# A change to a kernel

A Trainium2 kernel in raw Bass. Each change is traced through the code before it is run; then its result is given, and at the end why.

## The inputs

From the reference program:

~~~python
D_MODEL = 1024
BATCH = 1
SEQ = 256
DEPTH = 2
N_HEADS = 16
HEAD_DIM = D_MODEL // N_HEADS
D_FF = ((8 * D_MODEL // 3 + 127) // 128) * 128
CONV_WIDTH = 3
CHUNK = 64
Q_BLOCK = 128
N_A_LAYERS = DEPTH // 2
N_B_LAYERS = DEPTH - N_A_LAYERS
RMS_EPS = 1e-6
FORGET_BIAS = 3.0
N_MIXERS = 2
N_ATTN_LAYERS = (DEPTH + 1) // 2
N_REC_LAYERS = DEPTH // 2
HEAD_DIM_2 = 64
N_HEADS_2 = D_MODEL // HEAD_DIM_2
N_KV_HEADS = 2
GROUP = N_HEADS_2 // N_KV_HEADS
ATTN_WIDTH = N_HEADS_2 * HEAD_DIM_2
KV_WIDTH = N_KV_HEADS * HEAD_DIM_2
ATTN_IN = 2 * ATTN_WIDTH + 2 * KV_WIDTH
WINDOW = 128
ATTN_BLOCK = 128
ROPE_THETA = 500000.0
ROPE_DIM = HEAD_DIM_2 // 4
REC_HEADS = 8
REC_KEY_DIM = 128
REC_VALUE_DIM = D_MODEL // REC_HEADS
FORGET_DIM = REC_HEADS * REC_KEY_DIM
REC_WIDTH = REC_HEADS * REC_VALUE_DIM
REC_IN = 2 * FORGET_DIM + 2 * REC_WIDTH
REC_CHUNK = 32
NORM_EPS = 1e-6
_drawn_inputs = setup_inputs
def setup_inputs(seed=0):
    out = dict(first_inputs(seed))
    for name, value in second_inputs(seed + 1).items():
        if name != "x":
            out[name + "_2"] = value
    return out
def setup_inputs(seed=0):
    import zlib
    import numpy as np
    out = dict(_drawn_inputs(seed))
    spreads = {}
    factors = {'pre_norm_w_2': 3.141,
     'post_norm_w_2': 4.831,
     'attn_sinks_2': 5.254,
     'rec_lb_logits_2': 2.802,
     'rec_gnorm_w_2': 27.207,
     'attn_b_out_2': 8.0}
    for name, (base, spread) in spreads.items():
        noise = np.random.default_rng([zlib.crc32(name.encode()), seed]).standard_normal(out[name].shape)
        drawn = base * np.exp(spread * noise) if base else spread * noise
        out[name] = __import__('jax').numpy.asarray(drawn.astype(out[name].dtype))
    for name, factor in factors.items():
        out[name] = (out[name] * factor).astype(out[name].dtype)
    return out
~~~

## The kernel

This version passes the check below. Parts that the changes do not touch are left out, as marked.

~~~python
from contextlib import ExitStack
import numpy as np
import concourse.bass as bass
from concourse import mybir
F32 = mybir.dt.float32
F32R = mybir.dt.float32r
BF16 = mybir.dt.bfloat16
I32 = mybir.dt.int32
I8 = mybir.dt.int8
ALU = mybir.AluOpType
ACT = mybir.ActivationFunctionType
AX = mybir.AxisListType
P = 128
D = 1024
T = 256
TT = T // P
KT = D // P
H = 16
DH = D // H
FF = 2816
NJ = FF // 256
KVW = 128
REC_H = 8
EPS = 1e-6
QSCALE = DH ** -0.5
# ... lines 26 to 39 left out
U0, E0 = {}, {}
V_FREED, S_FREED = [], []
_u = _v = _s = 0
for _name, _kind, _n in PLAN:
    U0[_name], E0[_name] = _u, len(V_FREED)
    _u += UNITS_OF[_kind] * _n
    if _kind != "o":
        for _c in range(_n):
# ... lines 48 to 51 left out
            S_FREED.append(_s)
# ... lines 53 to 60 left out
def build(nc, stream, first, pvec, post_g, x_in, wf, bf, b_in, b_out, sinks, gnorm, pos, out):
    with ExitStack() as ctx:
        def sb(name, shape, dt=F32):
            return ctx.enter_context(nc.sbuf_tensor(name, shape, dt))
        def sem(name):
            return ctx.enter_context(nc.semaphore(name))
# ... lines 67 to 70 left out
        xT_hi, xT_lo = xT[:, :, 0, :], xT[:, :, 1, :]
# ... lines 72 to 75 left out
        qT = sb("qT", [P, KT, T])
        kT = sb("kT", [P, KT, T])
        vt = sb("vt", [P, TT, D])
# ... lines 79 to 110 left out
        psC = ctx.enter_context(nc.psum_tensor("psC", [P, 4, 512], F32))
        psD = ctx.enter_context(nc.psum_tensor("psD", [P, 4, 512], F32))
        psD_rows = psD[:, :, :].rearrange("p (t b) n -> p t (b n)", t=TT)
# ... lines 114 to 127 left out
        lo_done = sem("lo_done")
        unit_done = sem("unit_done")
        chunk_freed_v = sem("chunk_freed_v")
        chunk_freed_s = sem("chunk_freed_s")
# ... lines 132 to 166 left out
        sz = {n: sem(f"stick_{n}") for n in ("logit", "ln", "kept", "cleared", "split", "later", "exp", "prob", "out", "ohi", "olo")}
        sm = [{n: sem(f"{s}_{n}") for n in ("logit", "max", "exp", "norm", "turned", "pT", "out", "ohi", "olo") + more}
# ... lines 169 to 175 left out
                                            "picked", "copied", "gate", "o", "osq", "sums", "omean", "oscale", "scaled", "gated", "turned", "ohi", "olo")}
        stored = sem("stored")
        block = ctx.enter_context(nc.Block())
        def region(at, n):
            return arena[:, at:at + n]
# ... lines 181 to 187 stand in the diff
        flat = [xT[:, 4 * i:4 * i + 4].rearrange("p k i t -> p (k i t)") for i in range(2)]
        def up_bank(e, a):
            return (2 * (e % 2) + 2 + a) % 4
        st_khi, st_klo = ([heads2(o[:, :, :].rearrange("p k t -> p (k t)")[:, 5 * T:8 * T])] * 6
                          + [heads2(x[:, 768 * i:768 * i + 768]) for i in range(2)] for o, x in zip((oT_hi, oT_lo), flat))
        wf_sb = region(4608, KT * H).rearrange("p (k n) -> p k n", k=KT)
        wf_hi, wf_lo = (wf_r[:, i, :].rearrange("p (k n) -> p k n", k=KT) for i in range(2))
        ftmp = arena[0:H, 9984:10752].rearrange("p (i t) -> p i t", t=T)
        f_bias = region(3840, 384 * H).rearrange("p (h n) -> p h n", h=H)
        f_rows = nc.dram_tensor("f_rows", (H, T), F32, kind="Internal").ap()
        cv = region(0, 2048).rearrange("p (b g a t) -> p b g a t", b=2, g=2, a=2)
        ge = region(2048, 1024).rearrange("p (b n) -> p b n", b=2)
        gf = region(3072, 512)
        xs = region(3584, 1024).rearrange("p (g a t) -> p g a t", g=2, a=2)
        x_low = region(9344, 1024).rearrange("p (g a t) -> p g a t", g=2, a=2)
        qk_tok = region(2304, 2304).rearrange("p (t w) -> p t w", t=TT)
        kdup = region(4608, 512).rearrange("p (t g r d) -> p t g r d", t=TT, g=2, r=2)
        rtmp = region(5120, 1152).rearrange("p (i n d) -> p i n d", i=4, d=ROPE_HALF)
        bin_bc = region(6272, 1280)
# ... lines 207 to 209 left out
        gate_th = region(10112, 512).rearrange("p (a t) -> p a t", a=2)
        gated_t = region(10624, 512).rearrange("p (b n) -> p b n", b=2)
        half_bz = region(11136, KT)
        neg_sink = region(11144, H)
        keep_f = region(0, 2048)
        kk = region(2048, 2048)
        X = [region(4096, 2048), region(6144, 2048)]
        sc_diag = region(8192, 2048)
        sc_cross = region(10240, 1024)
# ... lines 219 to 225 left out
        cross_banks = psD[:, 2:4, :]
# ... lines 227 to 230 left out
        def window_out(p):
            return psD[:, 2 * (p % 2):2 * (p % 2) + 2, 384:512]
        def group_out(w, g):
            return psD[:, 0, :] if g == 3 else psC[:, ((3, 1, 2), (1, 3, 2))[w][g], :]
        def stick_unit(g, part):
# ... lines 236 to 241 stand in the diff
            return 3 * (g // 2) + g % 2
        def turned_bank(tt, b):
            return psC[:, 2 * ((E0["rec_z"] + b) % 2) + tt, :]
        def col(name, i=0, n=1):
            return pv[:, PV[name] + i:PV[name] + i + n]
        def bank(e, b):
            return psC[:, 2 * (e % 2) + b, :]
# ... lines 249 to 262 left out
        def o_bank(i, tt, c):
            if i in (0, 2, 4):
                return psC[:, 2 * tt + 1 - c, :]
            return psD[:, 2 * tt + c, :]
        def xpart(n, b):
            if n % 2:
                return psD[:, b, :]
            return psC[:, 2 * ((E_FIRST[n] + 1) % 2) + b, :] if b < 2 else psD[:, b - 2, :]
# ... lines 271 to 276 left out
        def kv_tile(k, tt):
            return (xpart(4, tt) if k < 4 else psD[:, tt, :])[:, P * (k % 4):P * (k % 4) + P]
# ... lines 279 to 281 left out
        def spread_bank(n):
            return psD[:, 0 if n % 2 else 3, 0:T]
# ... lines 284 to 294 left out
        def _(sp):
            for q in range(4):
                sp.dma_start(early[:, q, :], first[q]).then_inc(early_loaded[q], 16)
# ... lines 298 to 321 left out
        def _(pool):
# ... lines 323 to 327 left out
            def keep(view, op, fill, base, pattern, mult):
                return nc.gpsimd.affine_select(out=view, in_=view, compare_op=op, fill=fill, base=base,
                                               pattern=pattern, channel_multiplier=mult)
# ... lines 331 to 334 left out
            keep(ident_b[:, :], ALU.not_equal, 1.0, 0, [[-1, P]], 1).then_inc(first_consts, 1)
            keep(neg_tri[:, :], ALU.is_ge, 0.0, 0, [[-1, P]], 1).then_inc(first_consts, 1)
# ... lines 337 to 348 left out
            keep(mask_level[:, 0, :], ALU.not_equal, 1.0, 0, [[-1, P]], 1).then_inc(consts_pool, 1)
            for a in (0, 256):
                keep(mask_window[:, a:a + P], ALU.is_ge, NEG, 0, [[-1, P]], 1).then_inc(consts_pool, 1)
            keep(mask_window[:, P:2 * P], ALU.is_gt, NEG, 0, [[1, P]], -1).then_inc(consts_pool, 1)
            def clear_sums(p):
                pool.wait_ge(sz["kept"], p + 1)
                for a in (0, 2 * P):
                    ins = keep(st_soft[p % 2][:, :, a:a + P], ALU.is_gt, 0.0, 0, [[0, 2], [1, P]], -1)
                ins.then_inc(sz["cleared"], 1)
# ... lines 358 to 364 stand in the diff
                clear_sums(2 * g + 1)
                clear_probs(2 * g)
                clear_probs(2 * g + 1)
            clear_group(0)
            for li, m in enumerate(LEVELS):
                half = level_view(mask_level[:, li + 1, :], m)[:, :, 1, :]
                keep(half, ALU.is_ge, 0.0, 0, [[-2 * m, P // (2 * m)], [0, m]], 1).then_inc(pool_step, 1)
# ... lines 372 to 374 left out
            for li, m in enumerate(LEVELS):
                half = level_view(mask_level[:, li + 1, :], m)[:, :, 1, :]
                keep(half, ALU.is_ge, 0.0, m - 1, [[2 * m, P // (2 * m)], [0, m]], -1).then_inc(consts_pool, 1)
# ... lines 378 to 395 left out
            def forget_bias():
# ... lines 397 to 402 left out
                for g in range(4):
# ... lines 404 to 407 left out
                    keep(f_bias[:, heads_, 2 * P:384], ALU.is_ge, NEG, 0, [[0, 4], [-1, P]], 1).then_inc(forget["masked"], 1)
# ... lines 409 to 430 left out
        def _(act):
# ... lines 432 to 477 left out
            def first_pre():
                for b in range(4):
                    act.wait_ge(early_loaded[b], 16)
                    for i in range(2):
                        k = 2 * b + i
                        ins = nc.scalar.activation(xT_hi[:, k, :], early[:, b, T * i:T * i + T], ACT.Copy, scale=col("sb_pre", k))
# ... lines 484 to 488 left out
            def pre(n, gain):
                for b in range(4):
# ... lines 491 to 494 left out
                    for k in (2 * b, 2 * b + 1):
                        act.wait_ge(xT_turned, bank_turned(n, k))
                        rows = slice(P if n % 2 and k == 0 else 0, T)
                        ins = nc.scalar.activation((oT_hi if n == 2 else xT_hi)[:, k, rows], xtile(n, k)[:, rows], ACT.Copy,
# ... lines 499 to 514 left out
            def first_tile_early(n, gain):
                act.wait_ge(xT_turned, KT * TT * (n - 1) + KT)
                nc.scalar.activation(xT_hi[:, 0, 0:P], xtile(n, 0)[:, 0:P], ACT.Copy, scale=col(gain, 0)).then_inc(early_x, 1)
                pre_square(n, 0, 0)
            def kv_x(tt):
                for k in range(KT):
                    if k % 4 == 0:
                        act.wait_ge(xT_turned, KT * TT * 3 + KT * tt + k + 4)
                    ins = nc.scalar.activation(xT_hi[:, k, tt * P:tt * P + P], kv_tile(k, tt), ACT.Copy, scale=col("at_pre", k))
# ... lines 524 to 529 left out
            def keys_x(b):
                act.wait_ge(xT_lo_done, xt_base(2) + b + 1)
                for k in (2 * b, 2 * b + 1):
                    ins = nc.scalar.activation(xT_hi[:, k, :], xpart(2, b)[:, (k % 2) * T:(k % 2) * T + T], ACT.Copy, scale=col("kv", k))
# ... lines 534 to 540 left out
            def evac(name, c, dst, n):
                chunk_wait(name, c)
                act.wait_ge(row_scale, TT * n + 2)
                nc.scalar.activation(dst, bank(E0[name] + c, 1), ACT.Copy, scale=st[:, 2 * n, 4, 1:2]).then_inc(chunk_freed_s, 1)
            def rec_values(c):
                chunk_wait("rec_i", c)
                act.wait_ge(row_scale, TT * 5 + 2)
                for tt in range(TT):
                    ins = nc.scalar.activation(vt[:, tt, 512 * c:512 * c + 512], bank(E0["rec_i"] + c, tt), ACT.Copy,
                                               scale=st[:, 10, 4, tt:tt + 1])
                ins.then_inc(chunk_freed_s, 1)
            def conv_ffn(layer):
                f, u0, e0 = ffn[layer], U0[f"ffn{layer}"], E0[f"ffn{layer}"]
# ... lines 554 to 564 left out
                def lower(j, up_done):
                    for g in range(2):
                        at = up_bank(e0, 2 * g)
# ... lines 568 to 601 left out
                with act.Fori(0, (NJ - 5) // 2) as i:
                    for par in range(2):
                        j = 2 * i + (3 + par)
                        def split(k):
                            first = u0 + 3 * (3 + par) + k
                            split_hi(first + 6 * i, first % HL, first % RAW, i * (6 // RAW) + whole_loads(first), False)
# ... lines 608 to 617 left out
            def stick():
                s = sz
                u0 = U0["sb_qk0"]
                def soft(p):
                    act.wait_ge(s["logit"], p + 1)
                    if p >= 2:
                        act.wait_ge(s["split"], p - 1)
                    part = st_soft[p % 2]
                    settle(nc.scalar.activation(part, psD[:, 2 * (p % 2):2 * (p % 2) + 2, 0:384], ACT.Abs))
                    settle(nc.scalar.activation(part, part, ACT.Exp, scale=-1.0))
# ... lines 628 to 636 stand in the diff
                def values_evac(i):
                    e = E0[f"sb_v{i}"]
                    act.wait_ge(unit_done, u0 + 6 * i + 6)
                    act.wait_ge(row_scale, TT)
                    for tt in range(TT):
                        ins = nc.scalar.activation(vt[:, tt, 512 * i:512 * i + 512], bank(e, tt), ACT.Copy, scale=st[:, 0, 4, tt:tt + 1])
# ... lines 643 to 655 stand in the diff
                        split_to(u0 + 3 * g + 7)
                    probs(2 * g + 1)
                    split_to(u0 + 3 * g + 8)
                out_hi(3)
            def pair_exps(w, p):
                s = sm[w]
                act.wait_ge(s["max"], p + 1)
                for r in range(2):
                    i = 2 * p + r
                    for q, (a, b) in enumerate(((0, P), (P, 384))):
                        part = pair_p[p % 3][:, r, a:b]
                        ins = nc.scalar.activation(part, part, ACT.Exp, bias=nmx[:, w, i, q:q + 1], accum_out=sums[:, w, i, q:q + 1])
                if w:
                    pair = esink[:, 2 * p:2 * p + 2, :]
                    ins = nc.scalar.activation(pair, pair, ACT.Exp)
                ins.then_inc(s["exp"], 1)
            def probs_turned(w, p):
# ... lines 673 to 676 left out
                nc.scalar.activation(pair_pT[w][p % 2], psD[:, 2 * (p % 2):2 * (p % 2) + 2, 0:384], ACT.Copy).then_inc(s["pT"], 1)
            def fox():
                s = sm[0]
                u0 = U0["fox_k0"]
                def out_hi(g):
                    act.wait_ge(s["out"], g + 1)
                    nc.scalar.activation(oT_hi[:, 2 * g:2 * g + 2, :].rearrange("p k t -> p (k t)"), group_out(1, g), ACT.Copy).then_inc(s["ohi"], 1)
                def values_evac(i):
# ... lines 685 to 687 left out
                    for tt in range(TT):
                        ins = nc.scalar.activation(vt[:, tt, 512 * i:512 * i + 512], bank(e, tt), ACT.Copy, scale=st[:, 4, 4, tt:tt + 1])
                    ins.then_inc(chunk_freed_s, 1)
                for g in range(4):
                    if g == 2:
                        out_hi(1)
# ... lines 694 to 697 left out
                    if g % 2:
                        out_hi(g - 1)
# ... lines 700 to 703 left out
                out_hi(3)
            def window():
# ... lines 706 to 718 left out
                def out_hi(p):
                    act.wait_ge(s["gated"], p + 1)
                    nc.scalar.activation(oT_hi[:, p, :], gated_t[:, p % 2, :], ACT.Copy).then_inc(s["ohi"], 1)
                def copy_turned():
                    act.wait_ge(rope["turned"], 2)
                    act.wait_ge(rope["copied"], 1)
                    for b in range(2):
                        ins = nc.scalar.activation(qT[:, 4 + 2 * b:6 + 2 * b, :].rearrange("p k t -> p (k t)"), psC[:, 2 * b + 1, :],
                                                   ACT.Copy, scale=QSCALE)
# ... lines 728 to 737 left out
                out_hi(0)
                out_hi(1)
# ... lines 740 to 745 left out
                out_hi(2)
                out_hi(3)
# ... lines 748 to 754 left out
                out_hi(4)
                out_hi(5)
# ... lines 757 to 761 left out
                out_hi(6)
                out_hi(7)
# ... lines 764 to 842 left out
            def gate_silu(c):
                act.wait_ge(chunk_freed_v, V_FREED[E0["rec_z"] + c])
                act.wait_ge(chunk_freed_s, S_FREED[E0["rec_z"] + c])
# ... lines 846 to 881 left out
            def out_squares(tt):
                act.wait_ge(rec["o"], tt + 1)
                for b in range(2):
                    at = tt * D + 512 * b
                    nc.scalar.activation(X[0][:, at:at + 512], psD[:, 2 * tt + b, :], ACT.Square).then_inc(rec["osq"], 1)
            def out_hi(b):
                for tt in range(TT):
                    act.wait_ge(rec["turned"], 2 * b + tt + 1)
                    nc.scalar.activation(oT_hi[:, 4 * b:4 * b + 4, tt * P:tt * P + P], blocks4(turned_bank(tt, b)),
                                         ACT.Copy).then_inc(rec["ohi"], 1)
# ... lines 892 to 904 left out
        def _(dve):
# ... lines 906 to 984 left out
            def pre(n, gain):
                for b in range(4):
# ... lines 987 to 989 left out
                    for k in (2 * b, 2 * b + 1):
                        hi, lo = (oT_hi, oT_lo) if n == 2 else (xT_hi, xT_lo)
# ... lines 992 to 1023 left out
            def post(i):
# ... lines 1025 to 1049 left out
                if i < 5:
                    dve.wait_ge(norm_gain, 2 * TT * i + 3)
                    dve.wait_ge(norm_scale, TT * i + 2)
                    first = 256 if i % 2 else P
                    for cols, signal in ((slice(0, first), first_rows), (slice(first, 512), h_new)):
# ... lines 1055 to 1059 left out
                else:
                    update(1, 0)
                    dve.wait_ge(norm_gain, 2 * TT * i + 4)
                    for lo, hi, signal in ((512, 768, last_rows_new), (768, 1024, h_new)):
                        V.scalar_tensor_tensor(h[:, 1, lo:hi], hn[:, 1, lo:hi], st[:, n, 4, 1:2], h[:, 1, lo:hi], ALU.mult,
# ... lines 1065 to 1067 left out
            def evac(name, c, dst, n):
                chunk_wait(name, c)
                V.tensor_scalar(dst, bank(E0[name] + c, 0), st[:, 2 * n, 4, 0:1], None, ALU.mult).then_inc(chunk_freed_v, 1)
            def along(ap, a=2):
                return ap.rearrange("p (a t) -> p a t", a=a)
            row_bc = scale_row[:, :].unsqueeze(1).to_broadcast([P, 2, T])
            def evac_features(name, c, dst, scale=None, signal=None, first=0):
                chunk_wait(name, c)
                for b in range(2):
                    k = 4 * (c - first) + 2 * b
                    src, out_ = along(bank(E0[name] + c, b)), dst[:, k:k + 2, :]
                    if scale is None:
                        ins = V.tensor_tensor(out_, src, row_bc, ALU.mult)
                    else:
                        ins = V.scalar_tensor_tensor(out_, src, scale, row_bc, ALU.mult, ALU.mult)
# ... lines 1083 to 1088 left out
            def conv_ffn(layer):
                f, u0, e0 = ffn[layer], U0[f"ffn{layer}"], E0[f"ffn{layer}"]
                def scaled(j, up_done, first=False):
                    for g in range(2):
                        if first:
                            dve.wait_ge(unit_done, up_done)
                            part = along(psC[:, 2 * (e0 % 2) + g, :])
                        else:
# ... lines 1097 to 1100 left out
                            at = up_bank(e0, 2 * g)
# ... lines 1102 to 1105 left out
                        V.tensor_tensor(xs[:, g], part, row_bc, ALU.mult).then_inc(f["scaled"], 1)
# ... lines 1107 to 1145 left out
                with dve.Fori(0, (NJ - 5) // 2) as i:
                    for par in range(2):
                        j = 2 * i + (3 + par)
                        def split(k):
                            first = u0 + 3 * (3 + par) + k
                            split_lo(first + 6 * i, first % HL, first % RAW)
# ... lines 1152 to 1157 left out
                        gate_lo(j, (3 + par) % 2)
                nsplit[0] = u0 + 3 * (NJ - 2) + 2
                for j in (NJ - 2, NJ - 1):
                    chunk(j)
            def stick():
                s = sz
# ... lines 1164 to 1170 stand in the diff
                    V.tensor_tensor(kT[:, 2 * g:2 * g + 2, :], along(bank(e0 + stick_chunk(g, 1), 0)), row_bc, ALU.mult).then_inc(chunk_freed_v, 1)
                def keep(p):
                    dve.wait_ge(s["ln"], p + 1)
                    part = st_soft[p % 2]
                    V.scalar_tensor_tensor(part, psD[:, 2 * (p % 2):2 * (p % 2) + 2, 0:384], 0.0, part, ALU.max, ALU.add).then_inc(s["kept"], 1)
# ... lines 1176 to 1184 left out
                def out_lo(g):
                    dve.wait_ge(s["ohi"], g + 1)
                    hi, lo = (o[:, 2 * g:2 * g + 2, :].rearrange("p k t -> p (k t)") for o in (oT_hi, oT_lo))
                    V.tensor_tensor(lo, group_out(0, g), hi.bitcast(F32), ALU.subtract).then_inc(s["olo"], 1)
                queries(0)
                keys(0)
                split_to(u0 + 4)
                for g in range(4):
# ... lines 1193 to 1198 stand in the diff
                    cut(2 * g)
                    if g % 2 == 0:
                        queries(g + 1)
# ... lines 1202 to 1209 stand in the diff
                    if g == 1:
                        queries(2)
                    split_to(u0 + 3 * g + 7)
                    if g == 1:
                        rope_angles()
                out_lo(3)
            def pair_max(w, p):
# ... lines 1217 to 1223 left out
                for r in range(2):
                    i = 2 * p + r
                    for q, (a, b) in enumerate(((0, P), (P, 384))):
                        ins = V.tensor_tensor_reduce(pair_p[p % 3][:, r, a:b], psD[:, at + r, a:b],
# ... lines 1228 to 1236 left out
            def normalize(w, p):
                s = sm[w]
                pair = slice(2 * p, 2 * p + 2)
                dve.wait_ge(s["exp"], p + 1)
# ... lines 1241 to 1247 left out
            def keys_x(b):
                dve.wait_ge(kv_hi_done, b + 1)
                for k in (2 * b, 2 * b + 1):
                    ins = V.scalar_tensor_tensor(xT_lo[:, k, :], xpart(2, b)[:, (k % 2) * T:(k % 2) * T + T], col("kv", k),
                                                 xT_hi[:, k, :].bitcast(F32), ALU.mult, ALU.subtract)
                ins.then_inc(kv_lo_done, 1)
            def fox_keys(g):
                dve.wait_ge(unit_done, U0["fox_k0"] + fox_unit(g) + 1)
                V.tensor_tensor(kT[:, 2 * g:2 * g + 2, :], along(bank(E0["fox_k0"] + fox_chunk(g), 0)), row_bc, ALU.mult).then_inc(chunk_freed_v, 1)
            def fox():
                s = sm[0]
                u0 = U0["fox_k0"]
                def out_lo(g):
                    dve.wait_ge(s["ohi"], g + 1)
                    hi, lo = (o[:, 2 * g:2 * g + 2, :].rearrange("p k t -> p (k t)") for o in (oT_hi, oT_lo))
                    V.tensor_tensor(lo, group_out(1, g), hi.bitcast(F32), ALU.subtract).then_inc(s["olo"], 1)
                for g in range(4):
# ... lines 1265 to 1269 left out
                    if g:
                        out_lo(g - 1)
# ... lines 1272 to 1275 left out
                out_lo(3)
            heads = qk_tok.rearrange("p t (h d) -> p t h d", d=DH)
            def rope_rows(first, n, at):
                hd = heads[:, :, first:first + n, :]
# ... lines 1280 to 1288 left out
            def keys_and_values():
                e = E0["at_kv"]
                dve.wait_ge(unit_done, U0["at_kv"] + 1)
                for tt in range(TT):
                    kv, r = bank(e, tt), st[:, 8, 4, tt:tt + 1]
                    V.scalar_tensor_tensor(qk_tok[:, tt, D:D + KVW], kv[:, 0:KVW], r, bin_bc[:, D:D + KVW], ALU.mult, ALU.add)
                    ins = V.scalar_tensor_tensor(vt[:, tt, 0:KVW], kv[:, KVW:2 * KVW], r, bin_bc[:, D + KVW:D + 2 * KVW],
# ... lines 1296 to 1300 left out
                keys = qk_tok[:, :, D:D + KVW].rearrange("p t (g d) -> p t g d", g=2)
                V.tensor_copy(kdup[:, :, :, 0, :], keys)
                V.tensor_copy(kdup[:, :, :, 1, :], keys).then_inc(rope["applied"], 1)
            def queries(c):
                chunk_wait("at_q", c)
                for tt in range(TT):
                    ins = V.scalar_tensor_tensor(qk_tok[:, tt, 512 * c:512 * c + 512], bank(E0["at_q"] + c, tt),
# ... lines 1308 to 1312 left out
            def copy_turned():
                dve.wait_ge(rope["turned"], 1)
                for b in range(2):
                    V.tensor_scalar(qT[:, 2 * b:2 * b + 2, :].rearrange("p k t -> p (k t)"), psD[:, b, :], QSCALE, None, ALU.mult)
                V.tensor_copy(kT[:, 0:2, :].rearrange("p k t -> p (k t)"), psD[:, 2, :]).then_inc(rope["copied"], 1)
            def window():
                s = sm[1]
                u0 = U0["at_z"]
                def gate_rows(i):
                    dve.wait_ge(unit_done, u0 + i + 1)
                    V.tensor_tensor(zT[:, 2 * i:2 * i + 2, :], along(bank(E0["at_z"] + i, 0)), row_bc, ALU.mult).then_inc(gate["z"], 1)
# ... lines 1324 to 1334 left out
                def out_lo(p):
                    dve.wait_ge(s["ohi"], p + 1)
                    V.tensor_tensor(oT_lo[:, p, :], gated_t[:, p % 2, :], oT_hi[:, p, :].bitcast(F32), ALU.subtract).then_inc(s["olo"], 1)
# ... lines 1338 to 1614 left out
            def out_lo(b):
                for tt in range(TT):
                    dve.wait_ge(rec["ohi"], 2 * b + tt + 1)
                    V.tensor_tensor(oT_lo[:, 4 * b:4 * b + 4, tt * P:tt * P + P], blocks4(turned_bank(tt, b)),
                                    oT_hi[:, 4 * b:4 * b + 4, tt * P:tt * P + P].bitcast(F32), ALU.subtract).then_inc(rec["olo"], 1)
# ... lines 1620 to 1638 left out
        def _(pe):
# ... lines 1640 to 1681 left out
            def wait_banks(e):
                if e >= 2:
                    pe.wait_ge(chunk_freed_v, V_FREED[e - 2])
                    pe.wait_ge(chunk_freed_s, S_FREED[e - 2])
            def features_half(u, uslot, e, half, xt):
                hi = w_hi[:, uslot, :].rearrange("p (k n) -> p k n", k=4)
                lo = w_lo[:, uslot, :].rearrange("p (k n) -> p k n", k=4)
# ... lines 1689 to 1697 left out
            def up_wide(u, uslot, half, e, half_done, banks_free):
                hi = w_hi[:, uslot, :].rearrange("p (k n) -> p k n", k=4)
                lo = w_lo[:, uslot, :].rearrange("p (k n) -> p k n", k=4)
# ... lines 1701 to 1715 left out
            def features_first(u0, e, xt, n):
                for half in range(2):
                    u = u0 + half
                    hi, lo = (a(u).rearrange("p (k n) -> p k n", k=4) for a in (unit_hi, unit_lo))
# ... lines 1720 to 1759 left out
            def token_rows(u, out, half, tt, xt):
                hi = unit_hi(u).rearrange("p (k n) -> p k n", k=4)
                lo = unit_lo(u).rearrange("p (k n) -> p k n", k=4)
# ... lines 1763 to 1772 left out
            def narrow_first(u, e, xt, n):
                hi, lo = (a(u).rearrange("p (k n) -> p k n", k=KT) for a in (unit_hi, unit_lo))
# ... lines 1775 to 1804 left out
            def tokens_rounded_first(u, outs, half, xt):
                hi, lo = (a(u).rearrange("p (k n) -> p k n", k=4) for a in (unit_hi, unit_lo))
# ... lines 1807 to 1826 left out
            def quartered(u, e, xt):
                hi, lo = (a(u).rearrange("p (k n) -> p k n", k=KT) for a in (unit_hi, unit_lo))
# ... lines 1829 to 1864 left out
            def conv_ffn(layer):
                f, u0, e0 = ffn[layer], U0[f"ffn{layer}"], E0[f"ffn{layer}"]
                xt = (xT_hi, xT_lo)
                pre_n = 1 + 2 * layer
                def down_part(d, u, uslot, par, tt, c, first=False, last=False):
                    hi = w_hi[:, uslot, :].rearrange("p (k n) -> p k n", k=2)
                    lo = w_lo[:, uslot, :].rearrange("p (k n) -> p k n", k=2)
# ... lines 1872 to 1889 left out
                def up(j, u):
                    if j < 2:
                        wait_banks(e0 + j)
                    if j == 0:
                        features_first(u, e0, xt, pre_n)
                        return
                    for half in range(2):
                        up_wide(u + half, (u + half) % HL, half, e0, f["upper"], banks_free(j) if j > 1 else [None, (f["scaled"], 2)])
# ... lines 1898 to 1903 left out
                with pe.Fori(0, (NJ - 5) // 2) as i:
                    for par in range(2):
                        j0 = 3 + par
                        first = u0 + 3 * j0 - 1
                        for half in range(2):
                            up_wide(first + half + 6 * i, (first + half) % HL, half, e0, f["upper"], banks_free(2 * i + j0))
                        down(2 * i + (j0 - 1), first + 2 + 6 * i, (first + 2) % HL, (j0 - 1) % 2, False)
# ... lines 1911 to 1925 left out
            def features_piece(e, u, part):
# ... lines 1927 to 1930 left out
                hi, lo = (w(u).rearrange("p (k n) -> p k n", k=KT) for w in (unit_hi, unit_lo))
                out = bank(e, 0)[:, a * T:a * T + T]
                for k in range(4 * half, 4 * half + 4):
                    ins = product3(out, (hi[:, k, a * P:a * P + P], lo[:, k, a * P:a * P + P]), (xT_hi[:, k, :], xT_lo[:, k, :]),
# ... lines 1935 to 1937 left out
            def values_piece(e, u0, part):
# ... lines 1939 to 1944 left out
                hi, lo = (w(u).rearrange("p (k n) -> p k n", k=4) for w in (unit_hi, unit_lo))
                rows = slice(tt * P, tt * P + P)
                for k in (2 * pair, 2 * pair + 1):
                    kk_ = 4 * half + k
                    ins = product3(bank(e, tt), (xT_hi[:, kk_, rows], xT_lo[:, kk_, rows]), (hi[:, k, :], lo[:, k, :]),
# ... lines 1950 to 1952 left out
            def out_piece(i, u0, c, tt, tiles, first):
# ... lines 1954 to 1958 left out
                hi, lo = (w(u).rearrange("p (k n) -> p k n", k=4) for w in (unit_hi, unit_lo))
                rows = slice(tt * P, tt * P + P)
                for k in tiles:
                    ins = product3(o_bank(i, tt, c), (oT_hi[:, k, rows], oT_lo[:, k, rows]), (hi[:, k % 4, :], lo[:, k % 4, :]),
                                   start=(first and k == 0), stop=(k == KT - 1))
# ... lines 1964 to 1972 left out
            def turn_probs(w, p):
                s = sm[w]
                pe.wait_ge(s["norm"], p + 1)
                for r in range(2):
                    for b in range(3):
                        cols = slice(P * b, P * b + P)
                        ins = nc.tensor.transpose(psD[:, 2 * (p % 2) + r, cols], pair_p[p % 3][:, r, cols], ident[:, :])
                ins.then_inc(s["turned"], 1)
            def pair_logits(zs, p, keys, opens=False):
                for a, b, q in ((0, P, slice(0, P)), (P, 384, slice(P, T))):
                    for r, z in enumerate(zs):
                        rows = slice(DH * r, DH * r + DH)
                        ins = MM(z[:, a:b], qT[rows, p, q], kT[rows, keys, 0:b - a], start=(opens and a == 0), stop=(a > 0),
                                 skip_group_check=True)
                return ins
            def stick():
                s = sz
                e0, u0, uo = E0["sb_qk0"], U0["sb_qk0"], U0["sb_o"]
                def logit_banks(p):
                    return [psD[:, 2 * (p % 2) + r, :] for r in range(2)]
                def logits(g):
                    pe.wait_ge(chunk_freed_v, V_FREED[e0 + stick_chunk(g, 1)])
                    for p in (2 * g, 2 * g + 1):
                        if g:
                            pe.wait_ge(s["exp"], p - 1)
                        zs = logit_banks(p)
                        for r, z in enumerate(zs):
                            rows = slice(DH * r, DH * r + DH)
                            MM(z[:, 0:T], kT[rows, p, 0:P], qT[rows, p, :], start=True, stop=False, skip_group_check=True)
                        for r, z in enumerate(zs):
                            rows = slice(DH * r, DH * r + DH)
                            ins = MM(z[:, T:384], kT[rows, p, P:T], qT[rows, p, P:T], start=False, stop=False, skip_group_check=True)
                        ins.then_inc(s["logit"], 1)
                def later(p):
                    pe.wait_ge(s["split"], p + 1)
                    for r in range(2):
                        z = psD[:, 2 * (p % 2) + r, :]
# ... lines 2010 to 2013 left out
                def outs_group(g):
                    pe.wait_ge(s["prob"], 2 * g + 2)
                    pe.wait_ge(chunk_freed_s, S_FREED[E0[f"sb_v{g // 2}"]])
                    for i in range(2):
                        p, cols = 2 * g + i, group_out(0, g)[:, i * T:i * T + T]
# ... lines 2019 to 2048 stand in the diff
                    i, at = at // 24, at % 24
                    if at < 16:
                        features_piece(E0[f"sb_qk{i}"] + at // 4, U0[f"sb_qk{i}"] + at // 4, at % 4)
                    else:
                        values_piece(E0[f"sb_v{i}"], U0[f"sb_v{i}"], at - 16)
# ... lines 2054 to 2072 stand in the diff
                        later(LATER[at])
                    stream_piece(at)
                out_ready(2)
                piece(0, 0, (0, 1))
                piece(0, 0, (2, 3))
                outs_group(2)
# ... lines 2079 to 2087 left out
                outs_group(3)
# ... lines 2089 to 2094 left out
            def forget_product():
                pe.wait_ge(consts_dve, 2)
                out = psD[0:H, 2, 0:T]
                for b in range(4):
                    pe.wait_ge(kv_hi_done, b + 1)
                    for k in (2 * b, 2 * b + 1):
                        MM(out, wf_hi[:, k, :], xT_hi[:, k, :], start=(k == 0), stop=False, skip_group_check=True)
                        MM(out, wf_lo[:, k, :], xT_hi[:, k, :], start=False, stop=False, skip_group_check=True)
# ... lines 2103 to 2106 left out
            def fox():
                s = sm[0]
                pe.wait_ge(consts_pool, N_CONSTS)
                e0, u0, uo = E0["fox_k0"], U0["fox_k0"], U0["fox_o"]
                def keys(g, parts):
                    for part in parts:
                        features_piece(e0 + fox_chunk(g), u0 + fox_unit(g), part)
# ... lines 2114 to 2118 left out
                def logit_banks(p):
                    return [psD[:, 2 * (p % 2) + r, :] for r in range(2)]
                def logits(g):
                    pe.wait_ge(chunk_freed_v, V_FREED[e0 + fox_chunk(g)])
# ... lines 2123 to 2126 left out
                def outs_group(g):
                    pe.wait_ge(s["pT"], 2 * g + 2)
                    pe.wait_ge(chunk_freed_s, S_FREED[E0[f"fox_v{g // 2}"]])
                    for i in range(2):
                        p, cols = 2 * g + i, group_out(1, g)[:, i * T:i * T + T]
                        o = [cols[DH * r:DH * r + DH] for r in range(2)]
                        first = [(2 * p + r) * DH for r in range(2)]
                        for r in range(2):
                            MM(o[r], vt[:, 0, first[r]:first[r] + DH], pair_pT[0][i][:, r, 0:T], start=(i == 0), stop=False, skip_group_check=True)
                        for r in range(2):
                            ins = MM(o[r][:, P:T], vt[:, 1, first[r]:first[r] + DH], pair_pT[0][i][:, r, T:384], start=False, stop=True,
                                     skip_group_check=True)
                    ins.then_inc(s["out"], 1)
                def piece(c, tt, tiles):
                    return out_piece(2, uo, c, tt, tiles, True)
                pe.wait_ge(kv_lo_done, 4)
                keys(0, range(4))
                keys(1, range(2))
                logits(0)
                keys(1, range(2, 4))
                vals(0, range(4))
                turn_probs(0, 0)
                turn_probs(0, 1)
# ... lines 2150 to 2158 stand in the diff
                outs_group(1)
                logits(2)
                keys(3, range(2, 4))
                out_ready(1)
                vals(1, range(4))
                turn_probs(0, 4)
                turn_probs(0, 5)
                vals(1, range(4, 6))
                logits(3)
                vals(1, range(6, 8))
# ... lines 2169 to 2183 stand in the diff
                    piece(c, 0, (4, 5))
                out_ready(4)
                for c in range(2):
                    piece(c, 0, (6,))
                last_pieces(piece, [(4, 5), (6, 7)])
            def window():
# ... lines 2190 to 2197 left out
                def piece(c, tt, tiles):
                    return out_piece(4, uo, c, tt, tiles, False)
                def logits(g):
# ... lines 2201 to 2204 left out
                    for p in (2 * g, 2 * g + 1):
                        zs = [psD[:, 2 * (p % 2) + r, :] for r in range(2)]
                        pair_logits(zs, p, p // 4, True).then_inc(s["logit"], 1)
                def outs_group(g):
                    pe.wait_ge(s["pT"], 2 * g + 2)
                    for p in (2 * g, 2 * g + 1):
                        home, probs, key = window_out(p), pair_pT[1][p % 2], slice((p // 4) * DH, (p // 4) * DH + DH)
                        for r in range(2):
                            MM(home[DH * r:DH * r + DH, 0, :], vt[:, 0, key], probs[:, r, 0:P], start=True, stop=True, skip_group_check=True)
                        for r in range(2):
                            MM(home[DH * r:DH * r + DH, 1, :], vt[:, 0, key], probs[:, r, P:T], start=True, stop=False, skip_group_check=True)
                        for r in range(2):
                            ins = MM(home[DH * r:DH * r + DH, 1, :], vt[:, 1, key], probs[:, r, T:384], start=False, stop=True,
                                     skip_group_check=True)
                        ins.then_inc(s["out"], 1)
# ... lines 2220 to 2238 left out
                outs_group(0)
# ... lines 2240 to 2246 left out
                outs_group(1)
# ... lines 2248 to 2258 left out
                outs_group(2)
# ... lines 2260 to 2272 left out
                outs_group(3)
# ... lines 2274 to 2280 left out
            xt = (xT_hi, xT_lo)
# ... lines 2282 to 2298 left out
            tokens_rounded_first(u, [bank(E0["at_q"], tt) for tt in range(TT)], 0, xt)
            spread_scales(4)
            tokens_half(u + 1, [bank(E0["at_q"], tt) for tt in range(TT)], 1, xt)
            e, u = E0["at_q"] + 1, U0["at_q"] + 2
            wait_banks(e)
            tokens_half(u, [bank(e, tt) for tt in range(TT)], 0, xt)
            pe.wait_ge(rope["applied"], 2)
            for k in range(4):
                for tt in range(TT):
                    at = (k % 2) * T + tt * P
                    nc.tensor.transpose(psD[:, k // 2, at:at + P], qk_tok[:, tt, k * P:k * P + P], ident[:, :])
# ... lines 2310 to 2357 left out
            def outputs(tt):
                pe.wait_ge(chunk_freed_v, V_FREED[E0["rec_i"] + 1])
                pe.wait_ge(chunk_freed_s, S_FREED[E0["rec_i"] + 1])
# ... lines 2361 to 2371 left out
            def turn_outputs(b):
                pe.wait_ge(chunk_freed_v, V_FREED[E0["rec_z"] + b])
                pe.wait_ge(chunk_freed_s, S_FREED[E0["rec_z"] + b])
# ... lines 2375 to 2439 left out
def kernel(**a):
# ... lines 2441 to 2468 left out
    first = np.concatenate([x_feat, stream[0].reshape(P, 4, 512).transpose(1, 0, 2)], axis=2)
# ... lines 2470 to 2481 left out
~~~

## The check

Each version is built for the chip and then run in the instruction-level simulator with its race detector on. The run must end, and the outputs must be finite and agree with the reference within bounds. A version can fail by a data race, a semaphore race, a deadlock, NaN or inf, wrong values, a read of memory that it has not written, or a refusal by the build. The simulator fills memory that was never written with NaN and refuses most reads of bytes that still belong to an earlier tile.

## Change 1, to the kernel above

~~~diff
--- before.py
+++ after.py
@@ -181,7 +181,7 @@
         def heads2(ap):
             return ap.rearrange("p (h n) -> p h n", h=2)
         st_soft = [heads2(region(768 * i, 768)) for i in range(2)]
-        st_prob = [heads2(region(1536 + 768 * i, 768)) for i in range(2)]
+        st_prob = [heads2(region(1536 + 768 * i, 768)) for i in range(4)]
         early = region(6144, 4096).rearrange("p (q n) -> p q n", q=4)
         pair_p = [region(768 * i, 768).rearrange("p (h n) -> p h n", h=2) for i in range(3)]
         pair_pT = [[region(at + 768 * i, 768).rearrange("p (h n) -> p h n", h=2) for i in range(2)] for at in (2304, 8576)]
@@ -236,6 +236,8 @@
             return 6 * (g // 2) + 2 * (g % 2) + part
         def stick_chunk(g, part):
             return 5 * (g // 2) + 2 * (g % 2) + part
+        def query_bank(g):
+            return bank(E0["sb_qk0"] + stick_chunk(g, 0), int(g == 1))
         def fox_unit(g):
             return 4 * (g // 2) + g % 2
         def fox_chunk(g):
@@ -358,7 +360,7 @@
             def clear_probs(p):
                 pool.wait_ge(sz["exp"], p + 1)
                 for a in (0, 2 * P):
-                    ins = keep(st_prob[p % 2][:, :, a:a + P], ALU.is_gt, 0.0, 0, [[0, 2], [1, P]], -1)
+                    ins = keep(st_prob[p % 4][:, :, a:a + P], ALU.is_gt, 0.0, 0, [[0, 2], [1, P]], -1)
                 ins.then_inc(sz["prob"], 1)
             def clear_group(g):
                 clear_sums(2 * g)
@@ -628,9 +630,9 @@
                     nc.scalar.activation(part, part, ACT.Ln, bias=1.0).then_inc(s["ln"], 1)
                 def probs(p):
                     act.wait_ge(s["later"], p + 1)
-                    if p >= 2:
-                        act.wait_ge(s["out"], p // 2)
-                    nc.scalar.activation(st_prob[p % 2], psD[:, 2 * (p % 2):2 * (p % 2) + 2, 0:384], ACT.Exp).then_inc(s["exp"], 1)
+                    if p >= 4:
+                        act.wait_ge(s["out"], p // 2 - 1)
+                    nc.scalar.activation(st_prob[p % 4], psD[:, 2 * (p % 2):2 * (p % 2) + 2, 0:384], ACT.Exp).then_inc(s["exp"], 1)
                 def out_hi(g):
                     act.wait_ge(s["out"], g + 1)
                     nc.scalar.activation(oT_hi[:, 2 * g:2 * g + 2, :].rearrange("p k t -> p (k t)"), group_out(0, g), ACT.Copy).then_inc(s["ohi"], 1)
@@ -643,13 +645,14 @@
                     ins.then_inc(chunk_freed_s, 1)
                 for g in range(4):
                     if g == 2:
+                        out_hi(0)
                         out_hi(1)
                     soft(2 * g)
                     if g % 2:
                         values_evac(g // 2)
                     soft(2 * g + 1)
-                    if g % 2:
-                        out_hi(g - 1)
+                    if g == 3:
+                        out_hi(2)
                     split_to(u0 + 3 * g + 6)
                     probs(2 * g)
                     if g < 3:
@@ -1164,7 +1167,7 @@
                 e0, u0 = E0["sb_qk0"], U0["sb_qk0"]
                 def queries(g):
                     dve.wait_ge(unit_done, u0 + stick_unit(g, 0) + 1)
-                    V.scalar_tensor_tensor(qT[:, 2 * g:2 * g + 2, :], along(bank(e0 + stick_chunk(g, 0), 0)), QSCALE, row_bc, ALU.mult,
+                    V.scalar_tensor_tensor(qT[:, 2 * g:2 * g + 2, :], along(query_bank(g)), QSCALE, row_bc, ALU.mult,
                                            ALU.mult).then_inc(chunk_freed_v, 1)
                 def keys(g):
                     dve.wait_ge(unit_done, u0 + stick_unit(g, 1) + 1)
@@ -1193,6 +1196,7 @@
                     if g > 1:
                         keys(g)
                     if g == 2:
+                        out_lo(0)
                         out_lo(1)
                     split_to(u0 + 3 * g + 5)
                     keep(2 * g)
@@ -1202,8 +1206,8 @@
                     if g < 3:
                         split_to(u0 + 3 * g + 6)
                     keep(2 * g + 1)
-                    if g % 2:
-                        out_lo(g - 1)
+                    if g == 3:
+                        out_lo(2)
                     cut(2 * g + 1)
                     if g == 0:
                         keys(1)
@@ -2019,30 +2023,29 @@
                         o = [cols[DH * r:DH * r + DH] for r in range(2)]
                         first = [(2 * p + r) * DH for r in range(2)]
                         for r in range(2):
-                            MM(o[r], vt[:, 0, first[r]:first[r] + DH], st_prob[i][:, r, 0:T], start=(i == 0), stop=False, skip_group_check=True)
+                            MM(o[r], vt[:, 0, first[r]:first[r] + DH], st_prob[p % 4][:, r, 0:T], start=(i == 0), stop=False, skip_group_check=True)
                         for r in range(2):
-                            ins = MM(o[r][:, P:T], vt[:, 1, first[r]:first[r] + DH], st_prob[i][:, r, T:384], start=False, stop=True,
+                            ins = MM(o[r][:, P:T], vt[:, 1, first[r]:first[r] + DH], st_prob[p % 4][:, r, T:384], start=False, stop=True,
                                      skip_group_check=True)
                     ins.then_inc(s["out"], 1)
                 def out_ready(p):
                     pe.wait_ge(s["olo"], p)
                 def piece(c, tt, tiles):
                     return out_piece(0, uo, c, tt, tiles, True)
-                def first_rounded(e, u):
-                    wait_banks(e)
+                def first_rounded(u):
                     pe.wait_ge(hi_done, u + 1)
                     hi = unit_hi(u).rearrange("p (k n) -> p k n", k=KT)
                     for a in range(2):
                         for k in range(KT):
                             for x in (xT_hi, xT_lo):
-                                MM(bank(e, 0)[:, a * T:a * T + T], hi[:, k, a * P:a * P + P], x[:, k, :],
+                                MM(query_bank(1)[:, a * T:a * T + T], hi[:, k, a * P:a * P + P], x[:, k, :],
                                    start=(a == k == 0 and x is xT_hi), stop=False, skip_group_check=True)
-                def first_remainder(e, u):
+                def first_remainder(u):
                     pe.wait_ge(lo_done, u + 1)
                     lo = unit_lo(u).rearrange("p (k n) -> p k n", k=KT)
                     for a in range(2):
                         for k in range(KT):
-                            ins = MM(bank(e, 0)[:, a * T:a * T + T], lo[:, k, a * P:a * P + P], xT_hi[:, k, :], start=False,
+                            ins = MM(query_bank(1)[:, a * T:a * T + T], lo[:, k, a * P:a * P + P], xT_hi[:, k, :], start=False,
                                      stop=(k == KT - 1), skip_group_check=True)
                     ins.then_inc(unit_done, 1)
                 def stream_piece(at):
@@ -2054,19 +2057,18 @@
                 LATER = {15: 0, 19: 1, 27: 2, 31: 3, 39: 4, 43: 5}
                 quartered(u0, e0, (xT_hi, xT_lo))
                 quartered(u0 + 1, e0 + 1, (xT_hi, xT_lo))
-                first_rounded(e0 + 2, u0 + 2)
+                first_rounded(u0 + 2)
                 pe.wait_ge(first_consts, 2)
                 pe.wait_ge(consts_act, 2)
                 logits(0)
-                first_remainder(e0 + 2, u0 + 2)
+                first_remainder(u0 + 2)
                 for at in range(12, 48):
                     if at % 12 == 10:
                         g = at // 12
                         if g == 2:
+                            outs_group(0)
                             outs_group(1)
                         logits(g)
-                    if at == 26:
-                        outs_group(0)
                     if at == 40:
                         out_ready(1)
                     if at in LATER:
@@ -2150,9 +2152,8 @@
                 vals(0, range(4, 6))
                 logits(1)
                 vals(0, range(6, 8))
-                keys(2, range(2))
+                keys(2, range(4))
                 outs_group(0)
-                keys(2, range(2, 4))
                 turn_probs(0, 2)
                 turn_probs(0, 3)
                 keys(3, range(2))
@@ -2169,15 +2170,15 @@
                 out_ready(2)
                 piece(0, 1, (0, 1))
                 piece(0, 1, (2, 3))
-                outs_group(2)
                 piece(0, 0, (0, 1))
                 piece(0, 0, (2, 3)).then_inc(unit_done, 1)
+                outs_group(2)
                 turn_probs(0, 6)
                 turn_probs(0, 7)
                 piece(1, 0, (0, 1))
+                piece(1, 0, (2, 3))
                 out_ready(3)
                 piece(1, 1, (0, 1))
-                piece(1, 0, (2, 3))
                 piece(1, 1, (2, 3)).then_inc(unit_done, 1)
                 outs_group(3)
                 for c in range(2):
~~~

### Trace

1. Hunks in order.
 - `st_prob` grows from two to four regions of 768 columns in `arena`.
 - `query_bank(g)` is new. It takes bank half 1 for g = 1 and half 0 otherwise.
 - `clear_probs` (Pool) indexes `p % 4`.
 - `probs` (ACT) indexes `p % 4` and waits `out >= p // 2 - 1` from p = 4.
 - The ACT loop moves `out_hi(0)` from g = 1 to the head of g = 2. `out_hi(2)` stays in g = 3.
 - DVE `queries` reads `query_bank(g)`.
 - DVE `out_lo(0)` moves from g = 1 to g = 2, and `out_lo(2)` stays.
 - PE `outs_group` reads `st_prob[p % 4]`.
 - `first_rounded` and `first_remainder` write `query_bank(1)`, and `wait_banks(e0 + 2)` is removed.
 - PE `outs_group(0)` moves from at = 26 to at = 34.
 - In fox, `keys(2, range(4))` runs before `outs_group(0)`. `outs_group(2)` moves after the two `piece(0, 0, …)` calls, and `piece(1, 0, (2, 3))` moves before `out_ready(3)`.

2. Space of `st_prob`. The regions start at 1536, 2304, 3072 and 3840, and the last ends at 4608. `st_soft` covers 0 to 1536, `wf_sb` begins exactly at 4608, and `early` covers 6144 to 10240. None of these overlaps.
 The FFN buffers `ge`, `gf` and `xs` (2048 to 4608), `pair_pT[0]` (2304 to 3840) and `f_bias` (from 3840) do share bytes. The FFN chunk reads an input that comes after the stick output product, which needs `outs_group(3)`, the last reader of regions 2 and 3. Fox comes after that FFN.
 The scratch of `rope_angles()`, called in DVE g = 1, is in left-out lines. No printed view places it in 3072 to 4608.

3. Who writes and who reads each probability slot? `probs(0..3)` fill slots 0 to 3 with no wait on `out`, and nothing earlier in stick reads those slots. `probs(4)` reuses slot 0 and waits `out >= 1`, which `outs_group(0)`, the reader of p = 0 and 1, posts on its last matmul. `probs(5)` waits for the same value 1. `probs(6)` and `probs(7)` wait for 2, posted by `outs_group(1)`, which reads slots 2 and 3.
 The Pool clears slot `p % 4` after `exp >= p + 1`, and PE waits `prob >= 2 * g + 2`. An ACT rewrite is therefore behind the Pool as well, through PE. Indices agree on all three engines: p = 5 is slot 1 in `probs`, `clear_probs` and `outs_group`. The slots are ordered.

4. Query bank. The chunks of the queries are 0, 2, 5 and 7. With `bank(e, b)` = psC bank `2 * (e % 2) + b`, and taking `e0` as even (an odd value only swaps the pairs), chunk 0 is bank 0, chunk 1 is bank 2, and chunk 2 now sits in bank 1. Before, it was bank 0, which is why `wait_banks(e0 + 2)` waited for `queries(0)`. Does bank 1 have an earlier user?
 `queries(0)` and `keys(0)` read only `bank(…, 0)`, and `spread_bank(0)` is psD bank 3. The body of `quartered` is left out, but its consumers read half 0 only. PE against PE on one bank keeps issue order in any case, different row tiles apart, and these matmuls all use 128 rows. The Trainium skill's PSUM page states that an access to a different bank does not collide, so DVE reading bank 0 during these matmuls is allowed.

5. Accumulation in bank 1. The first matmul has `start` only for a = k = 0 with `xT_hi`, which clears the bits of the whole bank. The a = 1 half then overwrites on its first touch. This is one bank used by one group, and the remainder adds with start=False. `logits(0)`, which runs in between, writes psD. No bits are lost.
 `queries(1)` waits `unit_done >= u0 + 3`, posted by `first_remainder`, and reads the same `query_bank(1)`.

6. Next writer of bank 1 is the values chunk 4 (banks 0 and 1, at = 16). `wait_banks(4)` asks for `V_FREED[2]`, a cumulative count that includes `queries(0)`, `keys(0)` and `queries(1)`. That covers bank 0 (chunk 0) and bank 1 (chunk 2). The head of `values_piece` is left out, and the wait is unchanged there.
 The removed wait also ordered qT for `logits(0)`. That function waits for `V_FREED[e0 + 1]` itself, a count that includes `queries(0)`.

7. Moved `outs_group(0)`. It writes `group_out(0, 0)` = psC bank 3. From at = 26 to 34 the chunks use bank 2 (chunk 5), bank 0 (chunk 6) and bank 2 (chunk 7), so bank 3 is free. Chunk 9 at at = 40 uses banks 2 and 3, and `out_ready(1)` before it waits `olo >= 1`. `out_lo(0)` runs after `ohi >= 1`, so both reads of bank 3 are behind that wait.
 `outs_group(1)` writes bank 1, emptied by `values_evac(0)`, for which `S_FREED[sb_v0]` is waited. Pieces in bank 1 come after `out_ready(2)`.

8. Can the delay close a cycle?
 - PE at 34 waits prob 2 and prob 4. Prob 4 needs `probs(3)`, which needs `later(3)`, issued at at = 31.
 - ACT in g = 1 waits for logit 3 and 4 (PE at 22), `unit_done` 6 (at 23) and `later` 3 and 4, all issued before 34. It no longer waits for `out`.
 - Pool clears p = 2 and 3 after `kept` and `exp`, both from g = 1.
 - DVE in g = 1 no longer waits for `ohi`. `queries(2)` needs unit 6, done at at = 27.
 - DVE in g = 2 does `keys(2)` (unit 7, at = 31) before `out_lo(0)`. `logits(2)` needs `keys(2)` and exp 3 and 4, so PE passes 34 without `out_lo`.

9. Continuing: ACT g = 2 passes `out_hi(0)` and `out_hi(1)` once PE posts out 1 and 2, then takes `soft(4)`. DVE follows with `out_lo(0)`, `out_lo(1)`, `keep(4)` and `cut(4)`. PE at 39 waits for split 5, which follows. At 40, olo 1 is already due.
 In g = 3, `out_hi(2)` waits out 3. PE posts it after `out_ready(2)`, the pieces, prob 6 and `values_evac(1)`. That evacuation precedes `out_hi(2)` on ACT, and prob 6 comes from g = 2. The split calls keep their order, and the units PE needs up to 34 (unit 8) are split in g = 1. The chain ends.

10. Writes of `oT_hi` and `oT_lo` for group 0 cover columns 0 to 2T, while `st_khi` uses 5T to 8T. The later write of group 0 meets nothing there.

11. Fox, first move. `keys(2, 2..3)` belongs to the same unit and chunk as parts 0 and 1, so no later resource is needed. Its bank is half 0 of a psC pair (0 or 2), while `group_out(1, 0)` is bank 1. `unit_done` posts earlier, and its order among units is unchanged.

12. Fox, second move. `outs_group(2)` writes psC bank 2. `piece(0, 0)` is bank 1, `piece(0, 1)` bank 3, `piece(1, 0)` bank 0 and `piece(1, 1)` bank 2. Bank 2 is a real overlap between group 2 and `piece(1, 1, …)`. Is the read of group 2 before it?
 `out_ready(3)` still stands before `piece(1, 1, (0, 1))`, and `piece(1, 0, (2, 3))`, which moved ahead of it, is in bank 0. Its tiles 2 and 3 belong to group 1, covered by `out_ready(2)`. All reads of the first output unit precede its `unit_done`. The last piece of the second unit still carries that increment.
 The two `piece(0, 0)` calls use a unit that `piece(0, 1)` has already used, so delaying `outs_group(2)` adds no new dependency.

13. Weighing. No fault is found. The riskiest new access is the unguarded write of psC bank 1 by `first_rounded`. Its reader is ordered by `dve.wait_ge(unit_done, u0 + stick_unit(g, 0) + 1)`, and no printed earlier access of that bank by another engine exists. What remains uncertain is left-out scratch in arena columns 3072 to 4608 and the unseen body of `quartered`. The forecast is a pass.

Verdict before the run: it passes the check (chance of passing: 87 in 100).

### Result

The version failed with a data race.

~~~text
PsumBankConflict: PSUM bank conflict (core 0): Activation READ(psC) and the earlier PE WRITE(psC) both use PSUM bank 1, partitions 0-31, and nothing orders them: the earlier instruction is PE instruction #2378 and engine Activation is only synchronized with PE instructions through #2359.
Prior Instruction I-6013 :  PE Matmult wait:S[lo_done]>=62 out=[dt.float32@psC_set+512:[[2048, 128], [1, 512]]] in=[dt.float32r@w_hi_set+3072:[[6144, 128], [1, 512]], dt.float32r@oT_hi_set+512:[[2048, 128], [1, 128]]] start_tensor_calc=False stop_tensor_calc=False tile_size=(128, 128) tile_position=(0, 0) 
Current Instruction I-1000 : ACT Activation out=[dt.float32@vt_set+1536:[[2048, 128], [1, 512]]] in=[dt.float32@psC_set+512:[[2048, 128], [1, 512]], 0, dt.float32@st_set+81:[[216, 128], [1, 1]], 0] func=ActivationFunctionType.Copy  update:S[chunk_freed_s]++1
~~~

## Trying a fix

The ACT read is of psC bank 1 (+512) into `vt` +1536, token tile 1, columns from 512, so it is fox's `values_evac(1)`. The prior PE write reads `oT_hi` +512, tile 2 of token tile 0, so it belongs to `piece(0, 0, (2, 3))`, whose `o_bank(2, 0, 0)` is psC bank 1. Before the change `outs_group(2)` stood ahead of both `piece(0, 0, ...)` calls, and its wait for `S_FREED[E0["fox_v1"]]` also held them until ACT had emptied banks 0 and 1. Moving it below them removed that guard; `out_ready(2)` counts only `olo`. A repair must order the evacuation before `piece(0, 0, (0, 1))`, which has the same slip. A wait there keeps the new order. `piece(0, 1, ...)` uses bank 3, and `piece(1, 0, ...)` follows `outs_group(2)`.

~~~diff
--- before.py
+++ after.py
@@ -2171,4 +2171,5 @@
                 piece(0, 1, (0, 1))
                 piece(0, 1, (2, 3))
+                pe.wait_ge(chunk_freed_s, S_FREED[E0["fox_v1"]])
                 piece(0, 0, (0, 1))
                 piece(0, 0, (2, 3)).then_inc(unit_done, 1)
~~~

PE now passes into bank 1 only after the increment on the last matmul-result read of `values_evac(1)`, so both `piece(0, 0, ...)` calls follow it. The same count was awaited at this point before the change, together with `pT`, so the new wait should close no cycle. The remaining risk is a later fault that this one hid, in fox's moved pieces or in scratch on left-out lines. The other printed banks recount clean, which weighs for a pass. Chance of passing: 91 in 100.

The patched version passed the check.

The pass confirms that the missing order was the wait on `chunk_freed_s` before the pieces into bank 1, and shows no second fault that the check can find; the patched version was not run on a chip. The patch cures the fault and keeps the move, since both pieces still precede `outs_group(2)`. That `out_ready(2)` "counts only `olo`" rests on a left-out fox line; stick's namesake counts it.

## Why change 1 failed

The rule that decides the case is the check's bank conflict: two engines' accesses to one PSUM bank and partitions need an order. The PSUM page of the Trainium skill agrees: a TensorE write and a ScalarE read of one bank and quadrant at once raise `PSUM_COLLISION`. A chip could also lose the values, since the piece overwrites a bank not yet evacuated (not run).

The trace in hindsight. Step 12 went wrong: "delaying `outs_group(2)` adds no new dependency". It checked the weight unit and the bank that `outs_group(2)` writes, bank 2, but never listed the waits inside the moved call. It had itself placed `piece(0, 0)` in bank 1, yet did not ask which engine read bank 1 last.

The printed body of fox's `outs_group` shows the wait on `fox_v{g // 2}`. That `fox_v1` uses bank 1 is suggested by `out_ready(1)` directly before `vals(1, range(4))`: `group_out(1, 0)` is bank 1 and has to be read out first. Step 13 therefore was wrong to say "No fault is found" and ranked the wrong access as riskiest. Step 7 did name the `values_evac(0)` wait in stick; fox did not get the same treatment.

To carry over. When a call that contains a wait is moved below other instructions of the same engine, list its waits and ask which of the overtaken instructions relied on them, above all writes into a PSUM bank that another engine still evacuates.
